# A change to a kernel

A Trainium2 kernel in raw Bass. Each change is traced through the code before it is run; then its result is given, and at the end why.

## The inputs

From the reference program:

~~~python
D_MODEL = 1024
BATCH = 1
SEQ = 512
DEPTH = 2
ATT_HEADS = 8
ATT_KV_GROUPS = 2
ATT_HPG = ATT_HEADS // ATT_KV_GROUPS
HEAD_DIM = 64
D_ATT = ATT_HEADS * HEAD_DIM
D_KV = ATT_KV_GROUPS * HEAD_DIM
N_BRANCH = 3
CMP_LEN = 32
CMP_STRIDE = 16
CMP_HIDDEN = 256
SLC_BLOCK = 64
SLC_TOPN = 16
WINDOW = 512
Q_BLOCK = 128
SEL_FORCE = 1.0e4
REL_BUCKETS = 32
REL_MAX_DIST = 128
GMLP_GROUPS = 4
GMLP_GROUP_DIM = 64
D_GMLP = GMLP_GROUPS * GMLP_GROUP_DIM
GMLP_CHUNK = 128
SSM_HEADS = 4
SSM_HEAD_DIM = 64
D_SSM = SSM_HEADS * SSM_HEAD_DIM
SSM_GROUPS = 2
SSM_STATE = 128
SSM_CONV = 4
SSM_CHUNK = 256
D_XBC = D_SSM + 2 * SSM_GROUPS * SSM_STATE
D_MIX = D_ATT + D_GMLP + D_SSM
D_ATT_IN = D_ATT + 6 * D_KV + ATT_HEADS * N_BRANCH
D_GMLP_IN = 2 * D_GMLP
D_SSM_IN = D_SSM + D_XBC + SSM_HEADS
D_IN = D_ATT_IN + D_GMLP_IN + D_SSM_IN
D_FF = 2816
N_SUB = 3
ALPHA = (2 * DEPTH) ** 0.25
BETA = (8 * DEPTH) ** -0.25
LN_EPS = 1e-5
_first_inputs = first_inputs
D_MIX_2 = D_MODEL
def setup_inputs(seed=0):
    out = dict(first_inputs(seed))
    for name, value in second_inputs(seed + 1).items():
        if name != "x":
            out[name + "_2"] = value
    return out
def setup_inputs(seed=0):
    import zlib
    import numpy as np
    out = dict(_drawn_inputs(seed))
    spreads = {}
    factors = {'dn_norm_g_2': 5.558, 'sc_norm_g_2': 3.063, 'norm2_g_2': 2.956, 'final_norm_g_2': 2.863}
    for name, (base, spread) in spreads.items():
        noise = np.random.default_rng([zlib.crc32(name.encode()), seed]).standard_normal(out[name].shape)
        drawn = base * np.exp(spread * noise) if base else spread * noise
        out[name] = __import__('jax').numpy.asarray(drawn.astype(out[name].dtype))
    for name, factor in factors.items():
        out[name] = (out[name] * factor).astype(out[name].dtype)
    return out
~~~

## The kernel

This version passes the check below. Parts that the changes do not touch are left out, as marked.

~~~python
import math
from collections import namedtuple
from contextlib import ExitStack, contextmanager
import numpy as np
import concourse.bass as bass
from concourse import mybir
F32 = mybir.dt.float32
F32R = mybir.dt.float32r
ALU = mybir.AluOpType
ACT = mybir.ActivationFunctionType
AX = mybir.AxisListType
P = 128
# ... lines 13 to 15 left out
DT = D // P
F = 2816
FT = F // P
DEPTH = 2
# ... lines 20 to 22 left out
HEADS, GROUPS, HD = 8, 2, 64
# ... lines 24 to 36 left out
D_SSM, SH, SG, NSTATE, SCONV = 256, 4, 2, 128, 4
# ... lines 38 to 76 left out
class Ahead:
    def __init__(self, nc, tag, load, slots=2, first=None, count=0):
        self.landed = [nc.alloc_semaphore(f"{tag}_ahead{s}") for s in range(slots)]
        self.load = lambda sp, *slots: load(sp, self.landed, *slots)
        self.first, self.count = first, count
    def first_high_act(self, act, M):
        act.wait_ge(self.landed[0], self.count)
        return act.copy(M.early[:, 0], self.first(M))
    def first_low_dve(self, dve, M):
        return low_part(dve, M.early[:, 1], self.first(M), M.early[:, 0])
    def half_pe(self, pe, M, half, S=None):
        tokens = slice(2 * P * half, 2 * P * (half + 1))
        for k in range(DT):
            if S and k == HALF:
# ... lines 91 to 114 left out
def product(pe, out, stationary, moving, first, last):
    (sh, sl), (mh, ml) = stationary, moving
    pe.matmul(out, sh, mh, start=first, stop=False, skip_group_check=True)
    pe.matmul(out, sh, ml, start=False, stop=False, skip_group_check=True)
    return pe.matmul(out, sl, mh, start=False, stop=last, skip_group_check=True)
# ... lines 120 to 132 left out
def setup(nc, M, I, ahead, hid):
    order, AT_ONCE = [2, 0, 3, 1], 7
    on_dve = lambda n: (DT, DT, HALF, HALF + 2)[n]
    row_bank = lambda n: M.ps[:, (6, 4)[n % 2], :]
    row_slot = lambda n: n - 1
    with stage(nc, "setup", "consts tri_landed onehot x_landed rel_landed mask_row turned copied tape_ready tape_copied "
# ... lines 139 to 141 left out
        sb = tensors(nc, memory, "s_")
        onehot, relx, vectors = sb("onehot", T + P), sb("relx", HEADS), sb("vectors", DEPTH, P)
        flat = hid[:].rearrange("p f n -> p (f n)")
        tape = flat[:, KEPT * T:KEPT * T + HEADS * (T + P)].rearrange("p (h n) -> p h n", h=HEADS)
        ada, part = sb("ada_chunks", 4, DT, T), sb("ada_part", 3, T)
        xT, h, mod = hid[:, 0:DT, :], sb("h", 4, T), sb("mod", 2 * DT)
# ... lines 148 to 177 left out
        def _(pe):
# ... lines 179 to 203 left out
            def ada_column(n):
                c = order[n]
                pe.wait_ge(S.ada_partial, n + 1)
                for q in range(T // P):
                    mm = pe.matmul(M.ps[:, 7, 4 * c + q:4 * c + q + 1], part[:, n % 3, q * P:(q + 1) * P], M.ones[:, 0:1], start=True, stop=True)
# ... lines 209 to 213 left out
            def ada_rest(n):
                pe.wait_ge(S.ada_partial, n + 1)
                pe.matmul(row_bank(n), M.ones[:], part[:, n % 3, :], start=False, stop=True).then_inc(S.ada_rows, 1)
            def ada_turn(n):
                c = order[n]
                pe.wait_ge(S.row_copied, n - 1)
                for q in range(T // P):
                    mm = pe.matmul(M.ps[:, 7, 4 * c + q:4 * c + q + 1], part[0:1, row_slot(n), q * P:(q + 1) * P], M.ones[0:1, 0:1], start=True, stop=True)
# ... lines 222 to 242 left out
            pe.wait_ge(S.h_ready, HALF)
            first_product(range(HALF))
            pe.wait_ge(S.tri_landed, 16)
            for k in range(HALF, DT):
                if k > HALF:
# ... lines 248 to 251 left out
        def _(act):
# ... lines 253 to 268 left out
            def copy_row(n):
                act.wait_ge(S.ada_rows, n - 1)
                act.copy(part[0:1, row_slot(n), :], row_bank(n)[0:1, :]).then_inc(S.row_copied, 1)
            high_values(range(HALF))
# ... lines 273 to 275 left out
            high_values(range(HALF, DT))
        @block.vector
        def _(dve):
# ... lines 279 to 281 left out
            def ada_chunk(n):
# ... lines 283 to 285 left out
                dve.tensor_scalar(part[:, n % 3, :], ada[:, n, 0, :], M.ccol[:, 0:1], None, ALU.mult).then_inc(S.ada_mac, 1)
                for k in range(1, on_dve(n)):
                    if k == HALF:
                        dve.wait_ge(ada_landed[2 * n + 1], 16)
                    dve.wait_ge(S.ada_mac, sum(on_dve(j) - 1 for j in range(n)) + k)
                    dve.scalar_tensor_tensor(out=part[:, n % 3, :], in0=ada[:, n, k, :], scalar=M.ccol[:, k:k + 1],
                                             in1=part[:, n % 3, :], op0=ALU.mult, op1=ALU.add
# ... lines 293 to 306 left out
            def low(d):
                dve.wait_ge(S.h_high, d + 1)
                low_part(dve, M.h_low[:, d, :], h[:, d % 4, :], M.h_high[:, d, :]).then_inc(S.h_ready, 1)
# ... lines 310 to 335 left out
ADA_K, ADA_PARTS = 2, 3
class Ada:
# ... lines 338 to 350 left out
    def sum(self, dve, S, n):
        chunk, k = n // (DT // ADA_K), ADA_K * (n % (DT // ADA_K))
        part = self.part[:, chunk % ADA_PARTS, :]
        dve.wait_ge(self.landed(S, n), 16 * (n // self.in_flight + 1))
        if k == 0 and chunk >= ADA_PARTS:
            dve.wait_ge(S.ada_turned, chunk - ADA_PARTS + 1)
        for j in range(ADA_K):
            if k + j == 0:
                dve.tensor_scalar(part, self.slots[:, n % self.in_flight, j, :], self.M.ccol[:, 0:1], None, ALU.mult).then_inc(S.ada_mac, 1)
            else:
                dve.wait_ge(S.ada_mac, ADA_K * n + j)
                dve.scalar_tensor_tensor(out=part, in0=self.slots[:, n % self.in_flight, j, :], scalar=self.M.ccol[:, k + j:k + j + 1],
                                         in1=part, op0=ALU.mult, op1=ALU.add).then_inc(S.ada_mac, 1)
# ... lines 364 to 366 left out
    def columns_pe(self, pe, S, chunk):
# ... lines 368 to 370 left out
        for q in range(T // P):
            mm = pe.transpose(self.turned(chunk)[:, q * P:(q + 1) * P], self.part[:, chunk % ADA_PARTS, q * P:(q + 1) * P], self.M.ident[:])
        mm.then_inc(S.ada_turned, 1)
    def columns_dve(self, dve, S, chunk):
        l, c = self.columns[chunk]
        dve.wait_ge(S.ada_turned, chunk + 1)
        dve.tensor_reduce(self.sums[:, 4 * c:4 * c + 4], self.turned(chunk).rearrange("p (q n) -> p q n", n=P), AX.X, ALU.add
                          ).then_inc(S.ada_column, 1)
    def places(self):
        at, out = 0, []
        for part, l, s in self.finished:
            out.append((part, l, s, at))
            at += 16 if part == "shift" else 8
        return out, at
    def finish_dve(self, dve, S):
# ... lines 386 to 388 left out
        for part, l, s, at in self.places()[0]:
            shift, scale, gate = (self.sums[:, 24 * s + 8 * w:24 * s + 8 * (w + 1)] for w in range(3))
            bias = [M.columns[:, l, 24 * s + 8 * w:24 * s + 8 * (w + 1)] for w in range(3)]
            first, second = M.mod[:, at:at + 8], M.mod[:, at + 8:at + 16]
            if part == "shift":
# ... lines 394 to 396 left out
                link(dve.tensor_tensor(first, scale, bias[1], ALU.add))
                link(dve.scalar_tensor_tensor(out=second, in0=first, scalar=1.0, in1=b, op0=ALU.add, op1=ALU.mult))
                link(dve.scalar_tensor_tensor(out=first, in0=first, scalar=1.0, in1=g, op0=ALU.add, op1=ALU.mult))
                link(dve.tensor_tensor(second, second, bias[0], ALU.add))
                link(dve.tensor_tensor(second, second, shift, ALU.add))
            else:
                weight = 1.0 if s == 1 else 0.5
                link(dve.tensor_tensor(first, gate, bias[2], ALU.add))
                link(dve.tensor_scalar(first, first, 1.0, weight / ALPHA, ALU.add, ALU.mult))
# ... lines 406 to 414 left out
    def store(self, sp, S):
        sp.wait_ge(S.mod_copied, 1)
        for part, l, s, at in self.places()[0]:
            w, n = (slice(0, 2), 16) if part == "shift" else (slice(2, 3), 8)
# ... lines 419 to 426 left out
HALF = DT // 2
def half_tile(M, part, i, h):
    return part[:, HALF * h:HALF * (h + 1), i * P:(i + 1) * P]
# ... lines 430 to 439 left out
class Down:
    SLOTS = 4
    def __init__(self, nc, memory, tag, M, I, boundary, w_down, raw, rows_high, rows_low, following, gate=None, gate_there=False, extra=0, vec=None):
        sb = tensors(nc, memory, tag + "_")
# ... lines 444 to 447 left out
        self.raw, self.high, self.low = raw, rows_high, rows_low
# ... lines 449 to 497 left out
        high, low = act_parts
# ... lines 499 to 504 left out
    def last_pe(self, pe, S, parts):
        first = self.n - self.SLOTS
        twice = self.boundary.kind == "ln_rms"
        for i in range(TT - 1):
            for f in range(first, self.n):
# ... lines 510 to 512 left out
                if f == first and i >= 2 and not twice:
                    self.turn_pe(pe, S, i - 2)
            mm.then_inc(S.y_ready, 1)
        for c in range(2):
            for f in range(first, self.n):
# ... lines 518 to 525 left out
    def turn_pe(self, pe, S, i):
# ... lines 527 to 539 left out
        for d in range(DT):
            if i == TT - 1 and d == HALF:
# ... lines 542 to 546 left out
    def square_act(self, act, S, i, column, bias=None):
# ... lines 548 to 618 left out
    def var_halves_dve(self, dve, S, n, column, other, eps):
        first, second = self.M.stat[:, column:column + 1], self.M.stat[:, other:other + 1]
        dve.wait_ge(S.square_ready, n + 1)
        dve.tensor_scalar(first, first, 1.0 / D, eps, ALU.mult, ALU.add).then_inc(S.x_chain, 1)
        dve.wait_ge(S.square_ready, n + 2)
        dve.wait_ge(S.x_chain, 1)
        dve.tensor_scalar(first, second, 1.0 / D, first, ALU.mult, ALU.add).then_inc(S.var_ready, 1)
# ... lines 626 to 730 left out
        sb = tensors(nc, memory, tag + "_")
# ... lines 732 to 752 left out
def ffn_ahead(nc, M, tag, w_gate, w_up):
    return Ahead(nc, tag, lambda sp, landed, *slots: [ffn_load(sp, M, landed, w_gate, w_up, s, s) for s in slots or range(2)], first=ffn_first, count=32)
def ffn(nc, M, I, tag, w_gate, w_up, w_down, boundary, mine, ahead=None, ada=None, residual=None, hid=None, carried=True):
# ... lines 756 to 758 left out
    with ExitStack() as memory, stage(nc, tag, signals, mine) as (block, S):
        sb, sr = tensors(nc, memory, tag + "_"), rounded(nc, memory, tag + "_")
        kept = hid is not None
        hid = hid if kept else sb("hid", FT, T)
# ... lines 763 to 767 left out
        down = Down(nc, memory, tag, M, I, boundary, w_down, [rows[:, s, :] for s in range(3)], row_slots(w_high), row_slots(w_low),
                    ahead, res.g if res else None, vec=lambda n: hid[:, 2 * (TT + n):2 * (TT + n + 1), :].rearrange("p c n -> p (c n)"))
        down.rows_landed = [S.rows0_landed, S.rows1_landed, S.rows2_landed]
        down.ht = hid[:, 0:2 * TT, :].rearrange("p (i c) n -> p i (c n)", i=TT)
        first_pieces = [slice(0, HALF), slice(HALF, DT)]
        if ada:
            ada.slots = rows[:, 0:2].rearrange("p s (k n) -> p s k n", k=ADA_K)
            ada.part, ada.sums = sb("ada_part", ADA_PARTS, T), sb("ada_sums", 72)
# ... lines 776 to 778 left out
        def _(sp):
            if res:
                res.load(sp, S)
            for f in range(2, FT):
# ... lines 783 to 792 left out
            if ahead is not None:
                sp.wait_ge(S.wide_split, FT - 1)
                ahead.load(sp)
            for f in range(3, FT):
# ... lines 797 to 809 left out
        ada_last = FT - 5
        ada_at = [f * ada.pieces // ada_last for f in range(ada_last + 1)] if ada else None
        ada_chunks = lambda f: [c for c in range(len(ada.columns)) if ada_at[f - 1] < 4 * (c + 1) <= ada_at[f]]
        @block.tensor
        def _(pe):
            for f in range(FT):
# ... lines 816 to 818 left out
                if ada and 1 <= f - 2 <= ada_last:
                    for c in ada_chunks(f - 2):
# ... lines 821 to 823 left out
                if f == 0:
# ... lines 825 to 828 left out
                    for k in range(DT):
                        if k % HALF == 0:
                            pe.wait_ge(S.first_split, 1 + k // HALF)
# ... lines 832 to 842 left out
            for i in (2, 3, 0, 1):
                if i == 0:
                    pe.wait_ge(S.hidden_done, FT)
                mm = down.products(pe, i, 0, (hid_high[:, 0], hid_low[:, 0]))
            mm.then_inc(S.down_done, 1)
            for f in range(1, FT - down.SLOTS):
# ... lines 849 to 854 left out
        def _(act):
# ... lines 856 to 865 left out
            def split_rows(f):
                if f == 0:
                    act.wait_ge(S.projected, FT - 1)
                if f == 2:
                    act.wait_ge(S.projected, FT)
                down.high_act(act, S, f)
                act.copy(hid_high[:, f % 4], hid[:, f, :]).then_inc(S.rows_high, 1)
# ... lines 873 to 878 left out
            for f in range(2, FT):
                silu(f - 2)
                split(f)
            silu(FT - 2)
            split_rows(0)
            split_rows(1)
            silu(FT - 1)
            act.wait_ge(S.hidden_done, FT)
            for f in range(2, FT):
# ... lines 888 to 890 left out
        def _(dve):
# ... lines 892 to 894 left out
            def hidden(f):
# ... lines 896 to 898 left out
                dve.tensor_tensor(hid[:, f, :], sil[:, f % 2, :], M.ps[:, 2 * (f % 2) + 1, :], ALU.mult).then_inc(S.hidden_done, 1)
            def low_rows(f):
                if f == 0:
                    dve.wait_ge(S.projected, FT - 1)
                dve.wait_ge(S.rows_high, f + 1)
                down.low_dve(dve, S, f)
                low_part(dve, hid_low[:, f % 4], hid[:, f, :], hid_high[:, f % 4]).then_inc(S.rows_split, 1)
            def ada_pieces(f):
                if ada and 1 <= f <= ada_last:
                    for n in range(ada_at[f - 1], ada_at[f]):
# ... lines 909 to 915 left out
            for f in range(2, FT):
# ... lines 917 to 919 left out
                if ada and 1 <= f - 3 <= ada_last:
                    for c in ada_chunks(f - 3):
# ... lines 922 to 924 left out
                if ada and f == ada_last + 3:
                    ada.finish_dve(dve, S)
                if ada and f == ada_last + 4:
                    ada.copy_dve(dve, S)
            down.scale_dve(dve, S, 0)
            hidden(FT - 2)
            down.scale_dve(dve, S, 1)
            low_rows(0)
            down.scale_dve(dve, S, 2)
            low_rows(1)
            hidden(FT - 1)
            down.scale_dve(dve, S, 3)
            for f in range(2, FT):
                low_rows(f)
                if f + 2 < FT:
                    down.scale_dve(dve, S, f + 2)
# ... lines 941 to 952 stand in the diff
SEVEN_SIGNALS = (" block0 block1 block2 block3 block4 block5 block6 block7 form_high form_split form_done summed "
                 "base_copied middle_copied lower_copied c11 c12 c22 silu_left silu_right hid_left hid_right "
                 "h_copied t_summed t_high t_split")
def ffn_seven(nc, M, I, tag, w_gate, w_up, w_down, boundary, mine, ahead=None, ada=None, residual=None, PLAIN=2, ada_counts=()):
    UNITS = (FT - PLAIN) // 2
    at = form_places(UNITS)
    signals = ("wide_high wide_split projected silu_done hidden_done "
               "first_high first_split rows0_landed rows1_landed rows2_landed")
    signals += SEVEN_SIGNALS + DOWN_SIGNALS + CARRY_SIGNALS + (ADA_SIGNALS + " ada2_landed" if ada else "") + (RESIDUAL_SIGNALS if residual else "")
    with ExitStack() as memory, stage(nc, tag, signals, mine) as (block, S):
        sb, sr = tensors(nc, memory, tag + "_"), rounded(nc, memory, tag + "_")
        hid = sb("hid", FT, T)
        sil, rows = sb("sil", 2, T), sb("rows", 3, D)
        w_high, w_low = sr("w_high", 2, 2 * D), sr("w_low", 2, 2 * D)
        with ExitStack() as shared:
            gate = tensors(nc, shared, tag + "_")("gate", D)
        t_high, t_low = sr("t_high", 2, HALF, 2 * P), sr("t_low", 2, HALF, 2 * P)
# ... lines 970 to 975 left out
        down = Down(nc, memory, tag, M, I, boundary, w_down, [rows[:, s, :] for s in range(3)], row_slots(w_high), row_slots(w_low),
                    ahead, gate, vec=lambda n: hid[:, 2 * (TT + n):2 * (TT + n + 1), :].rearrange("p c n -> p (c n)"))
        down.rows_landed = [S.rows0_landed, S.rows1_landed, S.rows2_landed]
        down.ht = hid[:, 0:2 * TT, :].rearrange("p (i c) n -> p i (c n)", i=TT)
        first_pieces = [slice(0, HALF), slice(HALF, DT)]
        landed = mine.landed
        view = lambda w, s: w[:, s].rearrange("p (w k n) -> p w k n", w=2, k=DT)
        raw_units = [M.raw[:].rearrange("p s n -> p (s n)"), raw_other[:]]
        block_landed = [S.block0, S.block1, S.block2, S.block3, S.block4, S.block5, S.block6, S.block7]
        unit_slot = lambda u: (UNITS - 1 - u) % 2
        def raw(u, b):
            return raw_units[unit_slot(u)][:, b * D:(b + 1) * D]
        def block_wait(engine, u, b):
            engine.wait_ge(block_landed[4 * unit_slot(u) + b], 16 * (u // 2 + 1))
        RAW_PLACE = {"L11": L11, "L12": L12, "L22": L22, "S1": L21, "S2": L11, "S3": L21, "S4": L12}
        SUM_COUNT = {"S1": 1, "S2": 2, "S3": 3, "S4": 4}
        by_k = lambda ap: ap.rearrange("p (k n) -> p k n", k=HALF)
        flat = lambda ap: ap.rearrange("p k n -> p (k n)")
        early_high, early_low = by_k(flat(M.early[:, 0])), by_k(flat(M.early[:, 1]))
        h_part = lambda b, tokens: (M.h_high[:, HALF * b:HALF * (b + 1), tokens], M.h_low[:, HALF * b:HALF * (b + 1), tokens])
        T1, T2, T3, T4 = (t_high[:, 0], t_low[:, 0]), (early_high, early_low), (t_high[:, 1], t_low[:, 1]), h_part(0, RIGHT)
# ... lines 997 to 1008 stand in the diff
        ada_chunks = lambda k: [c for c in range(len(ada.columns)) if ada_at[k - 1] < 4 * (c + 1) <= ada_at[k]] if ada and 1 <= k <= ada_last else []
        if ada:
            ada.turned_banks = lambda c: 4 + c % 2 if any(c in ada_chunks(k - 2) for k in range(PLAIN)) else 1 + 2 * (c % 2)
            plain_chunks = sum(len(ada_chunks(k - 2)) for k in range(PLAIN))
        base_bank = lambda u: M.ps[:, 4 + u % 2, :]
        side_bank = lambda u: M.ps[:, 6 + u % 2, :]
        corner_bank = lambda u: M.ps[:, 2 * (u % 2), :]
        pair = lambda ap: ap.rearrange("p (f n) -> p f n", f=2)
        hid_part = lambda u, tokens: hid[:, PLAIN + 2 * u:PLAIN + 2 * u + 2, tokens]
        @block.sync
        def _(sp):
            def load_block(u, b):
                which, ks = b // 2, slice(HALF * (b % 2), HALF * (b % 2 + 1))
                f = PLAIN + 2 * u
# ... lines 1023 to 1036 stand in the diff
                sp.wait_ge(S.wide_split, PLAIN - 2)
            load_block(spent, L11)
            load_block(spent, L12)
            sp.wait_ge(S.wide_split, PLAIN - 1)
            load_block(spent, L21)
            load_block(spent, L22)
            for u in range(2, UNITS):
                sp.wait_ge(S.form_split, at[u - 2, "S3"] + 1)
                load_block(u, L21)
                sp.wait_ge(S.form_split, at[u - 2, "L22"] + 1)
                sp.wait_ge(S.summed, 4 * (u - 2) + 4)
                load_block(u, L11)
                load_block(u, L22)
                sp.wait_ge(S.form_split, at[u - 2, "S4"] + 1)
                load_block(u, L12)
            if ada:
                sp.wait_ge(S.ada_mac, ADA_K * ada.pieces)
# ... lines 1054 to 1057 left out
            if boundary.kind in ("ln", "ln_rms"):
                sp.wait_ge(S.form_done, at[UNITS - 1, "S1"] + 1)
# ... lines 1060 to 1063 left out
            for f in range(3, FT):
# ... lines 1065 to 1081 left out
        def _(pe):
            def ada_columns(k):
                for c in ada_chunks(k - 2):
                    if k < PLAIN:
                        pe.wait_ge(S.h_copied, TT - 1)
                    else:
                        pe.wait_ge(S.hidden_done, PLAIN)
                    ada.columns_pe(pe, S, c)
            def seven(u, name, bank, first):
                g = at[u, name]
                pe.wait_ge(S.form_split, g + 1)
                high, low = (by_k(form_slot(w, g % 4)) for w in (w_high, w_low))
                mh, ml = MOVING[name]
                for f in range(2):
                    cols = slice(f * P, (f + 1) * P)
                    for k in range(HALF):
                        mm = product(pe, bank[:, 2 * P * f:2 * P * (f + 1)], (high[:, k, cols], low[:, k, cols]), (mh[:, k], ml[:, k]),
                                     first and f == 0 and k == 0, k == HALF - 1)
                mm.then_inc(S.form_done, 1)
            def base_1(u):
                if u >= 2:
                    pe.wait_ge(S.hid_left, u - 1)
                else:
                    pe.wait_ge(S.h_copied, 2)
                    if ada:
                        pe.wait_ge(S.ada_column, plain_chunks)
                seven(u, "L11", base_bank(u), True)
            def corner_2(u):
                if u >= 2:
                    pe.wait_ge(S.c11, u - 1)
                else:
                    pe.wait_ge(S.hidden_done, PLAIN - 1 + u)
                seven(u, "L12", corner_bank(u), True)
            def side_5(u):
# ... lines 1116 to 1121 left out
                seven(u, "S1", side_bank(u), True)
            def base_6(u):
# ... lines 1124 to 1126 left out
                seven(u, "S2", base_bank(u), False)
            def base_7(u):
# ... lines 1129 to 1131 left out
                seven(u, "S3", base_bank(u), False)
            def base_4(u):
# ... lines 1134 to 1136 left out
                seven(u, "L22", base_bank(u), False)
# ... lines 1138 to 1140 left out
            for f in range(PLAIN):
                high, low = view(w_high, f % 2), view(w_low, f % 2)
                bank = lambda which: M.ps[:, 2 * (f % 2) + which, :]
                ada_columns(f)
                if f == 0:
                    mine.half_pe(pe, M, 1, S)
                    for k in range(DT):
                        if k % HALF == 0:
                            pe.wait_ge(S.first_split, 1 + k // HALF)
                        mm = product(pe, bank(1), (high[:, 1, k], low[:, 1, k]), (M.h_high[:, k, :], M.h_low[:, k, :]), k == 0, k == DT - 1)
                else:
                    pe.wait_ge(S.wide_split, f)
                    if f == 1:
                        pe.wait_ge(S.h_copied, 1)
                    else:
                        pe.wait_ge(S.hidden_done, f - 1)
                    for which in range(2):
                        for k in range(DT):
                            mm = product(pe, bank(which), (high[:, which, k], low[:, which, k]),
                                         (M.h_high[:, k, :], M.h_low[:, k, :]), k == 0, k == DT - 1)
                mm.then_inc(S.projected, 1)
            def ada_turn(k):
                if ada and k == ada_last + 3:
                    ada.turn_pe(pe, S)
            ada_columns(PLAIN)
            base_1(0)
            corner_2(0)
# ... lines 1168 to 1178 stand in the diff
                base_7(u)
                corner_2(u)
                base_4(u)
                ada_turn(PLAIN + u)
            side_3(UNITS - 1)
            pe.wait_ge(S.rows_split, 1)
            corner = (UNITS - 1) % 2
            for i in (1 - corner, corner, 2, 3):
                if i == corner:
                    pe.wait_ge(S.c11, UNITS)
                if i == 2:
                    pe.wait_ge(S.hid_left, UNITS)
                if i == 3:
                    pe.wait_ge(S.c12, UNITS)
                mm = down.products(pe, i, 0, (hid_high[:, 0], hid_low[:, 0]))
            mm.then_inc(S.down_done, 1)
            for f in range(1, FT - down.SLOTS):
# ... lines 1196 to 1201 left out
        def _(act):
# ... lines 1203 to 1217 left out
            def high_t(n, count, to):
                act.wait_ge(S.t_summed, count)
                if n == 1:
                    act.wait_ge(S.projected, 1)
                if n == 3:
                    act.wait_ge(S.projected, PLAIN)
                act.copy(to[0], t_sum[n]).then_inc(S.t_high, 1)
            def high(u, name):
                g = at[u, name]
                if name in SUM_COUNT:
                    act.wait_ge(S.summed, 4 * u + SUM_COUNT[name])
                else:
                    block_wait(act, u, RAW_PLACE[name])
                if g >= 4:
                    act.wait_ge(S.form_done, g - 3)
                elif g or PLAIN > 2:
                    act.wait_ge(S.projected, PLAIN - 1 + g // 2)
                act.copy(form_slot(w_high, g % 4), raw(u, RAW_PLACE[name])).then_inc(S.form_high, 1)
            def base_copy(u):
                act.wait_ge(S.form_done, at[u, "L11"] + 1)
                act.copy(hid_part(u, LEFT), pair(base_bank(u))).then_inc(S.base_copied, 1)
            def middle_copy(u):
                act.wait_ge(S.form_done, at[u, "S2"] + 1)
                act.copy(hid_part(u, RIGHT), pair(base_bank(u))).then_inc(S.middle_copied, 1)
            def lower_copy(u):
                act.wait_ge(S.form_done, at[u, "S3"] + 1)
                if u >= 2:
                    act.wait_ge(S.hid_right, u - 1)
                else:
                    act.wait_ge(S.hidden_done, PLAIN - 1 + u)
# ... lines 1248 to 1251 left out
            def silu_right(u):
                act.wait_ge(S.c12, u + 1)
                act.activation(hid_part(u, RIGHT), hid_part(u, RIGHT), ACT.Silu).then_inc(S.silu_right, 1)
            def split_rows(f):
# ... lines 1256 to 1258 left out
                if f >= PLAIN:
                    act.wait_ge(S.hid_right, (f - PLAIN) // 2 + 1)
                act.copy(hid_high[:, f % 4], hid[:, f, :]).then_inc(S.rows_high, 1)
# ... lines 1262 to 1268 left out
            if PLAIN == 2:
                high(0, "L11")
# ... lines 1271 to 1273 left out
                high(0, "L12")
                high_t(2, 4, T3)
            else:
                for f in range(2, PLAIN):
                    silu(f - 2)
                    split(f)
                    if f == 2:
                        high_t(0, 2, T1)
                        high_t(1, 3, T2)
                        high_t(2, 4, T3)
                silu(PLAIN - 2)
                high(0, "L11")
                high(0, "L12")
            silu(PLAIN - 1)
            high(0, "S2")
            high(0, "S1")
            base_copy(0)
# ... lines 1291 to 1299 stand in the diff
                    silu_right(u - 2)
                high(u, "S2")
                high(u - 1, "S4")
                base_copy(u)
                high(u, "S3")
                silu_left(u - 1)
                high(u, "L12")
                middle_copy(u)
                high(u, "L22")
            last = UNITS - 1
            high(last, "S4")
            lower_copy(last)
            split_rows(0)
            silu_right(last - 1)
            silu_left(last)
            split_rows(1)
            split_rows(2)
            silu_right(last)
            for f in range(3, FT):
                split_rows(f)
            down.norm_act(act, S)
        @block.vector
        def _(dve):
            def hidden(f):
                dve.wait_ge(S.silu_done, f + 1)
                dve.tensor_tensor(hid[:, f, :], sil[:, f % 2, :], M.ps[:, 2 * (f % 2) + 1, :], ALU.mult).then_inc(S.hidden_done, 1)
# ... lines 1326 to 1345 stand in the diff
                    ada.copy_dve(dve, S)
            def h_first():
                i = slice(0, P)
                dve.tensor_tensor(h_full[:, :, i], M.h_high[:, :, i].bitcast(F32), M.h_low[:, :, i].bitcast(F32), ALU.add
                                  ).then_inc(S.t_summed, 1)
            def sum_t(n, count, left, right):
                dve.wait_ge(S.t_summed, count - 1)
                dve.tensor_tensor(t_sum[n], left, right, ALU.subtract).then_inc(S.t_summed, 1)
            def low_t(n, count, to):
                dve.wait_ge(S.t_high, count)
                low_part(dve, to[1], t_sum[n], to[0]).then_inc(S.t_split, 1)
            def low(u, name):
                g = at[u, name]
                dve.wait_ge(S.form_high, g + 1)
                low_part(dve, form_slot(w_low, g % 4), raw(u, RAW_PLACE[name]), form_slot(w_high, g % 4)).then_inc(S.form_split, 1)
            def sum_1(u):
                block_wait(dve, u, L21)
                block_wait(dve, u, L22)
                dve.tensor_tensor(raw(u, L21), raw(u, L21), raw(u, L22), ALU.add).then_inc(S.summed, 1)
            def sum_2(u):
                dve.wait_ge(S.summed, 4 * u + 1)
                dve.wait_ge(S.form_split, at[u, "L11"] + 1)
                dve.tensor_tensor(raw(u, L11), raw(u, L21), raw(u, L11), ALU.subtract).then_inc(S.summed, 1)
            def sum_3(u):
                dve.wait_ge(S.summed, 4 * u + 2)
                dve.wait_ge(S.form_split, at[u, "S1"] + 1)
                dve.tensor_tensor(raw(u, L21), raw(u, L22), raw(u, L11), ALU.subtract).then_inc(S.summed, 1)
            def sum_4(u):
                dve.wait_ge(S.form_split, at[u, "L12"] + 1)
                dve.tensor_tensor(raw(u, L12), raw(u, L12), raw(u, L11), ALU.subtract).then_inc(S.summed, 1)
            def add_11(u):
                dve.wait_ge(S.form_done, at[u, "L12"] + 1)
# ... lines 1378 to 1382 left out
            def add_12(u):
                dve.wait_ge(S.form_done, at[u, "S4"] + 1)
                dve.wait_ge(S.middle_copied, u + 1)
                dve.tensor_tensor(hid_part(u, RIGHT), hid_part(u, RIGHT), pair(side_bank(u)), ALU.add).then_inc(S.c12, 1)
            def gated_left(u):
                dve.wait_ge(S.silu_left, u + 1)
                dve.wait_ge(S.form_done, at[u, "L22"] + 1)
                dve.tensor_tensor(hid_part(u, LEFT), hid_part(u, LEFT), pair(base_bank(u)), ALU.mult).then_inc(S.hid_left, 1)
            def gated_right(u):
                dve.wait_ge(S.silu_right, u + 1)
                dve.wait_ge(S.c22, u + 1)
                dve.tensor_tensor(hid_part(u, RIGHT), hid_part(u, RIGHT), pair(sil[:, u % 2, :]), ALU.mult).then_inc(S.hid_right, 1)
            def low_rows(f):
                dve.wait_ge(S.rows_high, f + 1)
                down.low_dve(dve, S, f)
                low_part(dve, hid_low[:, f % 4], hid[:, f, :], hid_high[:, f % 4]).then_inc(S.rows_split, 1)
# ... lines 1399 to 1403 left out
            def t_sums():
# ... lines 1405 to 1407 left out
                sum_t(0, 2, h_block(0, RIGHT), h_block(0, LEFT))
                sum_t(1, 3, h_block(1, RIGHT), t_sum[0])
            if PLAIN == 2:
                t_sums()
                low(0, "L11")
                hidden(0)
                low_t(0, 1, T1)
                sum_t(2, 4, h_block(1, RIGHT), h_block(0, RIGHT))
                low_t(1, 2, T2)
                sum_1(0)
                sum_2(0)
                low(0, "L12")
                low_t(2, 3, T3)
                sum_t(3, 5, h_block(1, LEFT), t_sum[1])
            else:
                for f in range(2, PLAIN):
                    hidden(f - 2)
                    ada_sums(f, 0)
                    split(f)
                    if f == 2:
                        t_sums()
                        sum_t(2, 4, h_block(1, RIGHT), h_block(0, RIGHT))
                        sum_t(3, 5, h_block(1, LEFT), t_sum[1])
                    if f == 3:
                        low_t(0, 1, T1)
                        low_t(1, 2, T2)
                        low_t(2, 3, T3)
# ... lines 1435 to 1441 stand in the diff
            hidden(PLAIN - 1)
            low(0, "S2")
            low(0, "S1")
            sum_3(0)
# ... lines 1446 to 1456 stand in the diff
                low(u, "S1")
                add_22(u - 1)
                low(u, "S2")
                sum_3(u)
                add_11(u - 1)
                if u >= 2:
                    gated_right(u - 2)
                low(u - 1, "S4")
                ada_work(PLAIN + u)
                low(u, "S3")
                gated_left(u - 1)
                low(u, "L12")
                low(u, "L22")
                sum_4(u)
            last = UNITS - 1
            low(last, "S4")
            down.scale_dve(dve, S, 0)
            add_12(last - 1)
            add_22(last)
            down.scale_dve(dve, S, 1)
            low_rows(0)
# ... lines 1478 to 1485 stand in the diff
            down.scale_dve(dve, S, 3)
            for f in range(3, FT):
                if f + 1 < FT:
                    down.scale_dve(dve, S, f + 1)
                low_rows(f)
                if res and RESIDUAL_ROW + 2 <= f < RESIDUAL_ROW + 2 + TT:
                    res.tile_dve(dve, S, f - RESIDUAL_ROW - 2)
            down.norm_dve(dve, S)
SPLIT_SIGNALS = " w0_landed w1_landed w_high w_split"
def load_chunk(sp, M, landed, pieces, c):
    slot = M.raw[:, c % 2].rearrange("p (k n) -> p k n", k=DT)
    for cols, src in pieces[c]:
        sp.dma_start(slot[:, :, cols], src).then_inc(landed[c % 2], 16)
def chunks_ahead(nc, M, tag, pieces):
    first = lambda M: M.raw[:, 0].rearrange("p (k n) -> p k n", k=DT)[:, :, 0:P]
    return Ahead(nc, tag, lambda sp, landed: [load_chunk(sp, M, landed, pieces, c) for c in range(2)], first=first, count=16 * len(pieces[0]))
class Chunks:
    WIDTH = 256
    FIRST = [slice(0, HALF), slice(HALF, DT)]
# ... lines 1505 to 1507 left out
        self.high, self.low = (rounded(nc, memory, tag + "_")(name, 2, DT, self.WIDTH) for name in ("w_high", "w_low"))
        self.width = [max(cols.stop for cols, _ in p) for p in pieces]
        self.landings = [16 * sum(len(pieces[j]) for j in range(c % 2, c + 1, 2)) for c in range(len(pieces))]
    def load_all(self, sp, S, first, ahead):
        for c in range(first, len(self.pieces)):
# ... lines 1513 to 1540 left out
def project(nc, M, I, tag, chunks, tiles, others=(), mine=None, ahead=None, dve_steps=None, act_steps=None, residual=None, pe_steps=None,
# ... lines 1542 to 1548 left out
    with ExitStack() as memory, stage(nc, tag, signals, mine) as (block, S):
# ... lines 1550 to 1577 left out
        def _(pe):
            for n, (c, cols, i, _, _) in enumerate(tiles):
# ... lines 1580 to 1587 left out
                for k in range(DT if n else 0):
                    if n == 1 and k % HALF == 0:
                        pe.wait_ge(S.first_split, 1 + k // HALF)
# ... lines 1591 to 1731 left out
    scale, plan, spent, given, at = sum(cost for _, cost in pieces) / sum(room), [], 0.0, 0.0, 0
# ... lines 1733 to 1742 left out
def mixer1_attend(nc, M, A, I, l, mine, ahead):
# ... lines 1744 to 1757 left out
    with ExitStack() as memory, stage(nc, f"attn_{l}", signals, mine) as (block, S):
        sb = tensors(nc, memory, f"attn_{l}_")
# ... lines 1760 to 1763 left out
        sums, denom = sb("sums", 4, GROUPS, 2), sb("denom", 4, 2, GROUPS)
# ... lines 1765 to 1788 left out
        def _(pe):
# ... lines 1790 to 1846 left out
            def first_compression(pairs):
                if 0 in pairs:
                    last = max(n for n in range(len(tiles)) if n % 2 == 0)
                    pe.wait_ge(done[engine_of[last]], evacuated(last))
# ... lines 1851 to 1911 left out
        def _(act):
            def exps(m):
                p, b = m // 2, m % 2
                act.wait_ge(S.shifted, m + 1)
                for g in range(GROUPS):
                    ins = act.activation(probs(m, g), probs(m, g), ACT.Exp, bias=shift[:, m % 4, g:g + 1],
                                         accum_out=sums[:, p % 4, g, b:b + 1])
# ... lines 1919 to 1971 left out
        def _(dve):
# ... lines 1973 to 1991 left out
            def weigh(p):
# ... lines 1993 to 1995 left out
                dve.tensor_scalar(d.rearrange("p b g -> p g b"), sums[:, p % 4], 1e-30, None, ALU.max).then_inc(S.norm_chain, 1)
# ... lines 1997 to 2019 left out
            def convolve(c):
# ... lines 2021 to 2029 left out
                last = A.raw[:, c, SCONV - 1:]
                dve.scalar_tensor_tensor(out=last, in0=last, scalar=A.conv_w[:, SCONV - 1, c:c + 1], in1=out,
# ... lines 2032 to 2138 left out
        sb = tensors(nc, memory, f"rest_{l}_")
# ... lines 2140 to 2531 left out
def mix_out(nc, M, I, tag, w_out, boundary, mine, ahead, gate=None, first=False):
    with ExitStack() as memory, stage(nc, tag, "first_scaled first_high first_split" + DOWN_SIGNALS, mine) as (block, S):
        sb, sr = tensors(nc, memory, tag + "_"), rounded(nc, memory, tag + "_")
# ... lines 2535 to 2541 left out
        half = lambda w, c: w[:, T // 2 if first and c == 0 else c * T:(c + 1) * T]
# ... lines 2543 to 2551 left out
        def _(pe):
            if first:
# ... lines 2554 to 2557 left out
            for c in range(2):
                pe.wait_ge((S.first_split, S.rows_split)[c], 1)
                for i in range(TT):
                    tokens = slice(i * P, (i + 1) * P)
                    mm = product(pe, half(M.ps[:, 2 * i:2 * i + 2, :].rearrange("p c n -> p (c n)"), c),
                                 (parts(0)[0][:, tokens], parts(0)[1][:, tokens]), (half(down.high[0], c), half(down.low[0], c)),
                                 c == 1 or not first, False)
# ... lines 2565 to 2604 left out
def mixer1(nc, M, I, l, mine, ahead):
    with ExitStack() as outer:
        A = Memory()
        A.layer = l
        sb = tensors(nc, outer, f"a{l}_")
# ... lines 2610 to 2644 left out
        mix_out(nc, M, I, f"out1_{l}", I.w_out[l], Boundary("ln", l, 1), rows_ahead, ahead, A.gate, first=True)
# ... lines 2646 to 2651 left out
def mixer2_project(nc, M, A, I, l, mine, ahead):
# ... lines 2653 to 2713 left out
    def sums(u):
# ... lines 2715 to 2777 left out
    pe_steps = {4 + u: sums(u) for u in range(2 * DH)}
# ... lines 2779 to 2790 left out
def mixer2_delta(nc, M, A, I, l, mine, ahead):
    UNITS = TT * LEVELS
# ... lines 2793 to 2796 left out
    with ExitStack() as memory, stage(nc, f"delta_{l}", "sums chain gains gain_exp g_rows diff decay rows_exp q_scaled kk qk "
# ... lines 2798 to 2834 left out
        def _(pe):
# ... lines 2836 to 2860 left out
            pe.matmul(M.ps[:, 7, 16:32], M.ones[:], g_all, start=True, stop=True).then_inc(S.sums, 1)
# ... lines 2862 to 3004 left out
            def high(e):
                act.wait_ge(landed[e % 4], 16 * (e // 4 + 1))
                if e >= 2:
                    act.wait_ge(S.product, place[e - 2] + 1)
                act.copy(w_high[:, e % 2], raw(e)).then_inc(S.w_high, 1)
# ... lines 3010 to 3094 left out
        def _(dve):
            link, gate_link = chain(dve, S.chain), chain(dve, S.gate_chain)
            def low(e):
                dve.wait_ge(S.w_high, e + 1)
                low_part(dve, w_low[:, e % 2], raw(e), w_high[:, e % 2]).then_inc(S.w_split, 1)
            def gated_convolution(n, part):
# ... lines 3101 to 3105 left out
                if part == 0:
# ... lines 3107 to 3111 left out
                j = part
                gate_link(dve.scalar_tensor_tensor(out=y, in0=x[:, j:j + T], scalar=A.sc_w[:, j, c:c + 1], in1=y,
                                                   op0=ALU.mult, op1=ALU.add))
                if part == SCCONV - 1:
# ... lines 3116 to 3147 left out
            dve.wait_ge(S.sums, 1)
# ... lines 3149 to 3262 left out
def mixer2(nc, M, I, l, mine, ahead):
    with ExitStack() as outer:
        A = Memory()
        A.layer = l
        sb = tensors(nc, outer, f"b{l}_")
# ... lines 3268 to 3293 left out
        mix_out(nc, M, I, f"out2_{l}", I.w_out_2[l], Boundary("rms", gain=I.norm2_g_2[l]), rows_ahead, ahead, first=True)
def program(nc, I, out):
    HELD.clear()
    with ExitStack() as memory:
        sb, sr = tensors(nc, memory, "m_"), rounded(nc, memory, "m_")
# ... lines 3299 to 3308 left out
        with ExitStack() as inner:
# ... lines 3310 to 3314 left out
            first_ahead = wide("ffn0", 0, 0)
            M.tape_stored = nc.alloc_semaphore("tape_stored")
            first_ahead.landed.append(M.tape_stored)
            first_memory = ExitStack()
            hid = tensors(nc, first_memory, "m_")("hid", FT, T)
            M.open_early(nc, "first")
            setup(nc, M, I, first_ahead, hid)
            for l in range(DEPTH):
                first = l == 0
                columns = [(l, c) for c in range(4 if first else 6, 16)]
                finished = ([("gate", 0, 0)] if first else []) + [("shift", l, 1), ("gate", l, 1), ("shift", l, 2)]
                project_ahead = chunks_ahead(nc, M, f"proj1_{l}", mixer1_part(I.w_in[l], EARLY))
                ada = Ada(M, I, columns, finished)
                if first:
                    ffn(nc, M, I, f"ffn0_{l}", I.ffn_w1[l, 0], I.ffn_w3[l, 0], I.ffn_w2[l, 0], Boundary("ln", l, 0),
                        first_ahead, project_ahead, ada=ada, hid=hid, carried=False)
                    first_memory.close()
# ... lines 3332 to 3338 stand in the diff
                    after = first_ahead = wide("ffn0", 1, 0)
                    boundary = Boundary("ln", l, 2)
                    ada = Ada(M, I, [(0, 16), (0, 17)] + [(1, c) for c in range(6)],
                              [("gate", 0, 2), ("shift", 1, 0), ("gate", 1, 0)])
                else:
# ... lines 3344 to 3350 stand in the diff
        M.levels, M.mask_neg = sb("levels", LEVELS, P), sb("mask_neg", P)
        for l in range(DEPTH):
            last = l == DEPTH - 1
            ffn_last = wide2(l)
            mixer2(nc, M, I, l, after, ffn_last)
            if last:
                after, boundary = None, Boundary("final", gain=I.final_norm_g_2, out=out)
            else:
                after = chunks_ahead(nc, M, f"proj2_{l + 1}", mixer2_chunks(I.w_in_2[l + 1]))
                boundary = Boundary("rms", gain=I.norm1_g_2[l + 1])
            ffn_seven(nc, M, I, f"ffn3_{l}", I.ffn_w_gate_2[l], I.ffn_w_up_2[l], I.ffn_w_down_2[l], boundary, ffn_last, after)
        M.early_scope.close()
_NAMES = ["x", "c", "rel_bias", "ada_w", "ada_b", "ln_g", "ln_b", "ffn_w1", "ffn_w3", "ffn_w2", "w_in", "w_out",
          "cmp_pe", "cmp_w1", "cmp_b1", "cmp_w2", "gmlp_ln_g", "gmlp_ln_b", "gmlp_ws", "gmlp_bs", "ssm_conv_w",
          "ssm_conv_b", "ssm_dt_bias", "ssm_a_log", "ssm_d", "ssm_norm_g", "norm1_g_2", "w_in_2", "dn_conv_w_2",
          "dn_a_log_2", "dn_dt_bias_2", "dn_norm_g_2", "sc_conv_w_2", "sc_norm_g_2", "w_out_2", "norm2_g_2",
          "ffn_w_gate_2", "ffn_w_up_2", "ffn_w_down_2", "final_norm_g_2"]
# ... lines 3368 to 3379 left out
~~~

## The check

Each version is built for the chip and then run in the instruction-level simulator with its race detector on. The run must end, and the outputs must be finite and agree with the reference within bounds. A version can fail by a data race, a semaphore race, a deadlock, NaN or inf, wrong values, a read of memory that it has not written, or a refusal by the build. The simulator fills memory that was never written with NaN and refuses most reads of bytes that still belong to an earlier tile.

## Change 1, to the kernel above

~~~diff
--- before.py
+++ after.py
@@ -941,12 +941,14 @@
             down.norm_dve(dve, S)
 LEFT, RIGHT = slice(0, 2 * P), slice(2 * P, 4 * P)
 L11, L12, L21, L22 = range(4)
-FIRST_FORMS = ("L11", "L12", "S2", "S1", "S3", "L22")
+FIRST_FORMS = ((0, "L11"), (0, "L12"), (0, "S2"), (0, "S1"), (0, "S3"), (1, "L11"), (0, "L22"))
 FORMS = ("L11", "S1", "S2", "S4", "S3", "L12", "L22")
 def form_places(units):
     at = {}
-    for u in range(units):
-        for name in FORMS if u else FIRST_FORMS:
+    for u, name in FIRST_FORMS:
+        at[u, name] = len(at)
+    for u in range(1, units):
+        for name in FORMS[1:] if u == 1 else FORMS:
             at[u - 1 if name == "S4" else u, name] = len(at)
     at[units - 1, "S4"] = len(at)
     return at
@@ -997,12 +999,12 @@
         MOVING = {"L11": h_part(0, LEFT), "L12": h_part(1, LEFT), "S4": h_part(1, RIGHT), "L22": T4, "S1": T1, "S2": T2, "S3": T3}
         h_full = hid[:, FT - DT:FT, :]
         h_block = lambda b, tokens: h_full[:, HALF * b:HALF * (b + 1), tokens]
-        t_sum = [by_k(hid[:, 6 + 2 * j:8 + 2 * j, :].rearrange("p c n -> p (c n)")) for j in range(3)] + [h_block(1, RIGHT)]
+        t_sum = [by_k(hid[:, 6 + 2 * j:8 + 2 * j, :].rearrange("p c n -> p (c n)")) for j in range(3)] + [h_block(0 if PLAIN <= 12 else 1, RIGHT)]
         res = Residual(nc, memory, tag, M, I, *residual, places=[hid[:, 2 * j:2 * j + 2, :].rearrange("p c n -> p (c n)") for j in range(2)]) if residual else None
         if ada:
             ada.in_flight = 3
             ada.slots = rows[:].rearrange("p s (k n) -> p s k n", k=ADA_K)
-            ada.part, ada.sums = hid[:, FT - DT:FT - DT + ADA_PARTS, :], sb("ada_sums", 72)
+            ada.part, ada.sums = hid[:, FT - (HALF if PLAIN <= 12 else DT):, :], sb("ada_sums", 72)
             ada.last_bank = 1
         ada_at = [sum(ada_counts[0:k + 1]) for k in range(len(ada_counts))]
         ada_last = len(ada_at) - 1
@@ -1023,14 +1025,17 @@
                 src = (w_gate, w_up)[which].rearrange("(k p) f -> p k f", p=P)[:, ks, f * P:(f + 2) * P]
                 sp.dma_start(by_k(raw(u, b)), src).then_inc(block_landed[4 * unit_slot(u) + b], 16)
             fresh, spent = (0, 1) if unit_slot(0) else (1, 0)
-            for b in (L11, L12, L21, L22):
-                load_block(fresh, b)
+            if PLAIN == 2:
+                for b in (L11, L12, L21, L22):
+                    load_block(fresh, b)
             for f in range(2, PLAIN):
                 if f == 2:
                     sp.wait_ge(S.first_split, len(first_pieces))
                 else:
                     sp.wait_ge(S.wide_split, f - 2)
                 ffn_load(sp, M, landed, w_gate, w_up, f % 2, f)
+                if f >= PLAIN - 4:
+                    load_block(fresh, (L11, L12, L21, L22)[f - PLAIN + 4])
             if PLAIN == 2:
                 sp.wait_ge(S.first_split, len(first_pieces))
             else:
@@ -1168,11 +1173,13 @@
             base_6(0)
             side_5(0)
             base_7(0)
+            base_1(1)
             base_4(0)
             ada_turn(PLAIN)
             for u in range(1, UNITS):
                 ada_columns(PLAIN + u)
-                base_1(u)
+                if u > 1:
+                    base_1(u)
                 side_5(u)
                 base_6(u)
                 side_3(u - 1)
@@ -1291,9 +1298,11 @@
             high_t(3, 5, T4)
             high(0, "S3")
             middle_copy(0)
+            high(1, "L11")
             high(0, "L22")
             for u in range(1, UNITS):
-                high(u, "L11")
+                if u > 1:
+                    high(u, "L11")
                 lower_copy(u - 1)
                 high(u, "S1")
                 if u >= 2:
@@ -1326,20 +1335,22 @@
             def split(f):
                 dve.wait_ge(S.wide_high, f)
                 low_part(dve, w_low[:, f % 2], M.raw[:, f % 2], w_high[:, f % 2]).then_inc(S.wide_split, 1)
-            def ada_columns(k):
-                for c in ada_chunks(k - 3):
+            def ada_columns(k, behind):
+                for c in ada_chunks(k - behind):
                     ada.columns_dve(dve, S, c)
             def ada_sums(k, part):
                 if ada and 1 <= k - 1 <= ada_last:
                     if ada_at[k - 2] == 0 and ada_at[k - 1]:
                         dve.wait_ge(S.t_summed, 5)
-                    middle = (ada_at[k - 2] + ada_at[k - 1]) // 2 if k < PLAIN else ada_at[k - 2]
+                    middle = (ada_at[k - 2] + ada_at[k - 1]) // 2 if 2 < k < PLAIN else ada_at[k - 2]
                     for n in (range(ada_at[k - 2], middle), range(middle, ada_at[k - 1]))[part]:
                         ada.sum(dve, S, n)
             def ada_work(k):
                 ada_sums(k, 1)
-                if k != PLAIN:
-                    ada_columns(k)
+                if k < PLAIN:
+                    ada_columns(k, 3)
+                else:
+                    ada_columns(k, 2)
                 if ada and k == ada_last + 3:
                     ada.finish_dve(dve, S)
                 if ada and k == ada_last + 4:
@@ -1435,7 +1446,7 @@
                     ada_work(f)
                 hidden(PLAIN - 2)
                 low(0, "L11")
-                ada_columns(PLAIN)
+                ada_columns(PLAIN, 3)
                 sum_1(0)
                 sum_2(0)
                 low(0, "L12")
@@ -1446,11 +1457,13 @@
             sum_4(0)
             low_t(3, 4, T4)
             low(0, "S3")
+            low(1, "L11")
             low(0, "L22")
             ada_work(PLAIN)
             for u in range(1, UNITS):
                 sum_1(u)
-                low(u, "L11")
+                if u > 1:
+                    low(u, "L11")
                 if u >= 2:
                     add_12(u - 2)
                 sum_2(u)
@@ -1478,8 +1491,8 @@
             add_11(last)
             gated_right(last - 1)
             down.scale_dve(dve, S, 2)
+            gated_left(last)
             low_rows(1)
-            gated_left(last)
             low_rows(2)
             add_12(last)
             gated_right(last)
@@ -3332,7 +3345,7 @@
                 else:
                     ffn_seven(nc, M, I, f"ffn0_{l}", I.ffn_w1[l, 0], I.ffn_w3[l, 0], I.ffn_w2[l, 0], Boundary("ln", l, 0),
                               first_ahead, project_ahead, ada=ada, residual=(l - 1, 2), PLAIN=14,
-                              ada_counts=(0, 0) + (4,) * 10)
+                              ada_counts=(0, 3, 4, 4, 3, 4, 4, 3, 4, 4, 4, 3))
                 ffn_second = wide("ffn2", l, 1)
                 mixer1(nc, M, I, l, project_ahead, ffn_second)
                 if first:
@@ -3344,7 +3357,7 @@
                     after = chunks_ahead(nc, M, "proj2_0", mixer2_chunks(I.w_in_2[0]))
                     boundary = Boundary("ln_rms", l, 2, I.norm1_g_2[0])
                     ada = Ada(M, I, [(1, 16), (1, 17)], [("gate", 1, 2)])
-                plain, counts = (12, (0, 0) + (4,) * 8) if first else (4, (0, 0, 3, 2, 2, 1))
+                plain, counts = (12, (0, 0) + (3,) * 10 + (2,)) if first else (2, (0, 2, 2, 1, 1, 1, 1))
                 ffn_seven(nc, M, I, f"ffn2_{l}", I.ffn_w1[l, 1], I.ffn_w3[l, 1], I.ffn_w2[l, 1], boundary, ffn_second, after,
                           ada=ada, residual=(l, 1), PLAIN=plain, ada_counts=counts)
         sb = tensors(nc, memory, "m_")
~~~

### Trace

1. The hunks in order.
 - Form order: `FIRST_FORMS` gains (1,"L11") between S3 and L22 of unit 0. `form_places` renumbers the slots of `w_high`/`w_low` and the counts of `form_high`, `form_split`, `form_done`.
 - `t_sum[3]` moves to `h_block(0, RIGHT)` for PLAIN ≤ 12. `ada.part` moves to `hid[18:22]` for PLAIN ≤ 12 and stays at 14.. otherwise.
 - SP: fresh blocks are loaded at once for PLAIN == 2, and inside the `f` loop otherwise (`block0..7`).
 - PE, ACT, DVE: L11 of unit 1 is moved before L22 of unit 0 (bank 5).
 - DVE: `ada_columns` takes `behind`, `ada_sums` sets an empty first part at k = 2, and `ada_work` uses 3 or 2 steps behind (`ada_column`, `ada_turned`, `t_summed`).
 - DVE tail: `gated_left(last)` comes before `low_rows(1)`.
 - Calls: new `ada_counts` for ffn0_1 (PLAIN 14), ffn2_0 (PLAIN 12) and ffn2_1, whose PLAIN goes from 4 to 2.

2. Form places by hand. First: L11_0=0, L12_0=1, S2_0=2, S1_0=3, S3_0=4, L11_1=5, L22_0=6. For u=1, `FORMS[1:]` gives S1_1=7, S2_1=8, S4_0=9, S3_1=10, L12_1=11, L22_1=12. For u=2: L11=13, S1=14, S2=15, S4_1=16, and so on.
 PE issues L11, L12, S2, S1, S3, L11_1, L22_0, then side_5(1), base_6(1), side_3(0), base_7(1), corner_2(1), base_4(1). That is the same order. ACT and DVE also run S3_0, L11_1, L22_0, S1_1, S2_1, S4_0, S3_1, L12_1, L22_1. The counts agree.

3. Slot reuse for L11_1, g=5. `act.wait_ge(S.form_done, g - 3)` waits for 2, the completion of L12_0 (g=1), which last used slot 1. L22_0, g=6, waits for 3, which is S2_0 in slot 2. DVE `low` waits for `form_high` 6 before writing the low slot, so it is covered too. `base_1(1)` writes bank 5; it waits for `h_copied` 2 and `ada_column >= plain_chunks`, which covers turned banks 4 and 5. This closes.

4. Does sum_2(1) overwrite raw L11 of unit 1 before the early split has read it? `dve.wait_ge(S.form_split, at[u, "L11"] + 1)` waits for 6, and `low` itself waited for the ACT copy. Closed.

5. SP loads. FT=22. PLAIN 14: UNITS=4, unit_slot(0)=1, fresh 0. PLAIN 12: UNITS=5, unit_slot(0)=0, fresh 1, spent 0. PLAIN 2: UNITS=10, fresh 0, spent 1. For PLAIN 14 the fresh blocks go out at f=10..13, for PLAIN 12 at f=8..11; indices 0..3 each occur once. Each block semaphore still gets 16 per unit. The SP waits in that loop are on `first_split` and `wide_split`, neither of which needs a form block. Closed.

6. `t_sum[3]` at PLAIN ≤ 12 is rows 14..17 RIGHT. Its writer `sum_t(3, 5, ...)` waits for `t_summed` 4, so `sum_t(2, ...)`, the last reader of `h_block(0, RIGHT)`, has completed. The next writer of those rows at PLAIN 12 is middle_copy(1), which waits for form_done 9; that needs DVE splits placed after `low_t(3, 4, T4)`. Closed. `ada.part` uses three of the rows 18..21. Its overlap with `h_block(1)` is guarded by the wait for `t_summed` 5, so the placement of that wait must be traced.

7. Ada counts. ffn0_1: 0+3+4+4+3+4+4+3+4+4+4+3 = 40 = 10 columns × 4, ada_last=11. ffn2_0: 30+2 = 32 = 8 × 4, ada_last=12, finish at k=15 and copy at k=16, within u ≤ 4. ffn2_1: 2+2+1+1+1+1 = 8 = 2 × 4. The totals agree.
 Column steps on DVE: k<PLAIN takes chunks(k-3), the `ada_columns(PLAIN, 3)` call takes chunks(PLAIN-3), and ada_work(PLAIN) takes chunks(PLAIN-2). No chunk is skipped or doubled. PE issues chunks(k-2) before unit step k, so DVE's wait for `ada_turned` can be met.

8. When does the first ada sum run in ffn0_1? The cumulative `ada_at` is 0, 3, 7, 11, .... The test `if ada_at[k - 2] == 0 and ada_at[k - 1]:` holds first at k=2: ada_at[0]=0, ada_at[1]=3. Under the old counts ada_at[1] was 0, so it held first at k=3.
 PLAIN=14 takes the DVE `else` branch. At f=2 the order is `hidden(f - 2)`, `ada_sums(f, 0)`, `split(f)`, and then under `if f == 2:` `t_sums()`, `sum_t(2, 4, ...)`, `sum_t(3, 5, ...)`.

9. Does the empty first part avoid the wait? At k=2, `2 < k < PLAIN` is false, so middle = ada_at[0] = 0 and part 0 runs over range(0, 0). But `dve.wait_ge(S.t_summed, 5)` stands above the choice of range and depends on neither `part` nor its length. So `ada_sums(2, 0)` issues that wait although it sums nothing.

10. Can another instruction bring `t_summed` to 5 before then? The printed increments are one in `h_first` and one in each `sum_t`, all on DVE. The fifth is that of `sum_t(3, 5, ...)`, which itself waits for 4 and stands later in the same DVE stream. `sum_t(0, 2, ...)` waits for 1, so only one increment is expected before the four sums. The sums are all behind the blocked wait. The left-out lines 1405 to 1407 are inside `t_sums`, also behind it. DVE is a strict FIFO by the Trainium skill's TensorE page, so nothing passes the wait. DVE stops at f=2. `split(2)` never runs, PE waits on `wide_split` 2, and ACT and SP follow.

11. The other calls. ffn2_0 has ada_at[1]=0 and ada_at[2]=3, so its wait comes at k=3, after `sum_t(3, ...)`. ffn2_1 has PLAIN=2 and calls `ada_work(2)` only after the sums in its PLAIN == 2 branch, so its wait is met. ffn3 has no ada. Only ffn0_1 stalls.

12. The tail swap. `gated_left(last)` waits for `silu_left(last)`, which ACT issues after `split_rows(0)` and before `split_rows(1)`, and for L22 of the last unit. PE's `side_3(UNITS - 1)` and its row 0 products before `i == 3` do not need `low_rows(1)`; that of `i == 3` waits for `c12`, whose `add_12(last)` comes later on DVE, and `low_rows(1)` does not wait for that product. No cycle there.

13. Weighing. The renumbering, the early L11 and the moved buffers close in steps 2 to 6. The wait of steps 8 to 10 waits for an increment further down its own queue, on every schedule, in the first phase of layer 1. Layer 0 shows no earlier fault in the printed lines. The forecast is a deadlock.

Verdict before the run: it deadlocks (chance of passing: 3 in 100).

### Result

The version deadlocked.

~~~text
DeadlockException: Deadlock detected!
simulate(): machine quiescent with 6 timeline(s) still parked — deadlock:
  Core 0: DVE waits for an instruction of its own.
  Core 0: DVE is stuck at I-13096 (EventSemaphore, just before kernel.py:121): ffn0_1_t_summed (Sem137) is 0 and must be >= 5. DVE I-13099 (TensorTensor, kernel.py:1360) would add 1, but comes 2 instructions after this wait, on the same engine; 4 more instructions would add to it.
  Core 0: PE is stuck at I-10714 (EventSemaphore, just before kernel.py:117): ffn0_1_wide_split (Sem105) is 1 and must be >= 2. DVE I-13097 (TensorTensor, kernel.py:121) would add 1, but comes 1 instruction after I-13096, where DVE is stuck; 11 more instructions would add to it.
  Core 0: SP is stuck at I-10414 (DMACopy, kernel.py:749): ffn0_1_wide_split (Sem105) is 1 and must be >= 2. DVE I-13097 (TensorTensor, kernel.py:121) would add 1, but comes 1 instruction after I-13096, where DVE is stuck; 11 more instructions would add to it.
  Core 0: PL is stuck at I-10537 (DMACopy, kernel.py:350): ffn0_1_ada_mac (Sem167) is 0 and must be >= 2. DVE I-13111 (TensorScalarPtr, kernel.py:359) would add 1, but comes 9 instructions after I-13096, where DVE is stuck; 79 more instructions would add to it.
  Core 0: ACT is stuck at I-12752 (TensorCopy, kernel.py:1231): ffn0_1_t_summed (Sem137) is 0 and must be >= 2. DVE I-13099 (TensorTensor, kernel.py:1360) would add 1, but comes 2 instructions after I-13096, where DVE is stuck; 4 more instructions would add to it.
~~~

## Trying a fix

Step 9 of the trace found it: `ada_sums(2, 0)` waits although its range is empty. That is DVE I-13096, `ffn0_1_t_summed` 0 of 5, two instructions ahead of its first increment, I-13099. A repair can tie the wait to a part that has pieces, keeping it before the first write of `ada.part`.

~~~diff
--- before.py
+++ after.py
@@ -1341,8 +1341,9 @@
             def ada_sums(k, part):
                 if ada and 1 <= k - 1 <= ada_last:
-                    if ada_at[k - 2] == 0 and ada_at[k - 1]:
+                    middle = (ada_at[k - 2] + ada_at[k - 1]) // 2 if 2 < k < PLAIN else ada_at[k - 2]
+                    pieces = (range(ada_at[k - 2], middle), range(middle, ada_at[k - 1]))[part]
+                    if pieces and ada_at[k - 2] == 0:
                         dve.wait_ge(S.t_summed, 5)
-                    middle = (ada_at[k - 2] + ada_at[k - 1]) // 2 if 2 < k < PLAIN else ada_at[k - 2]
-                    for n in (range(ada_at[k - 2], middle), range(middle, ada_at[k - 1]))[part]:
+                    for n in pieces:
                         ada.sum(dve, S, n)
             def ada_work(k):
~~~

In ffn0_1 the wait moves to `ada_work(2)`, behind `sum_t(3, 5, ...)` in the DVE stream, and still precedes the first sum. In ffn2_0 it stays in part 0 at k = 3, in ffn2_1 in part 1 at k = 2. The patch adds no increment. The risk is a second fault hidden so far, in left-out waits for the shifted column steps or in the PLAIN = 2 buffers. The printed counts close, so passing is likely. Chance of passing: 85 in 100.

The patched version passed the check.

The run confirms that the patched version ends and agrees with the reference; it was not run on a chip. The patch cures the fault and gives up no part of the change: the new counts and the empty first part at k = 2 stay. In `ffn2_0` the wait is issued in both parts at k = 3, as before; the second is met already. The renumbered forms and moved buffers passed only together, so no hunk is proven alone.

## Why change 1 failed

The rule that decides is that a wait cannot be met by increments that stand behind it in its own in-order stream. It comes from the code and the message; the Trainium skill's TensorE page calls VectorE strict FIFO, so a chip would hang too (not run). Before the change the counts `(0, 0) + (4,) * 10` protected these lines: the condition first held at k = 3, after the sums of f = 2.

The trace in hindsight. Steps 8 to 10 decided it, and they hold. Step 10 could not read the left-out lines of `t_sums`; the message settles that doubt. It finds `t_summed` at 0 and puts its first increment, I-13099, after the wait, and the printed `sum_t` makes each later increment wait for the one before it. The stalled PL load on `ada_mac`, not named in the trace, has the same root.

The trace named no second fault. The pass of the patched version, with only the wait moved, agrees with the closures in steps 2 to 7 and 12.

To carry over. When a count table is changed so that work starts one step earlier, find the first trip at which each guard conditioned on those counts fires. Check that its wait stands behind the increments it needs on the same engine, even where the guarded range is empty.
